# A change to a kernel

A Trainium2 kernel in raw Bass. Each change is traced through the code before it is run; then its result is given, and at the end why.

## The inputs

From the reference program:

~~~python
D_MODEL = 2048
BATCH = 1
SEQ = 256
DEPTH = 1
CHUNK = 64
EPS = 1e-6
S5_GROUPS = 32
S5_GROUP_DIM = 16
S5_WIDTH = S5_GROUPS * S5_GROUP_DIM
S5_STATE = 64
S5_DT_MIN = 1e-3
S5_DT_MAX = 1e-1
HG_HEADS = 6
HG_DK = 128
HG_DV = 128
HG_KEY_WIDTH = HG_HEADS * HG_DK
HG_WIDTH = HG_HEADS * HG_DV
ML_HEADS = 4
ML_DH = 192
ML_WIDTH = ML_HEADS * ML_DH
ML_CONV = 4
MIX_WIDTH = S5_WIDTH + HG_WIDTH + ML_WIDTH
N_BRANCH = 3
FFN_DIM = 5632
FFN_CONV = 3
IN_WIDTHS = (S5_WIDTH,
             HG_KEY_WIDTH, HG_KEY_WIDTH,
             HG_WIDTH, HG_WIDTH,
             ML_WIDTH, ML_WIDTH, ML_WIDTH,
             ML_HEADS, ML_HEADS,
             N_BRANCH * D_MODEL)
IN_TOTAL = 12040
_first_inputs = first_inputs
_narrow_inputs = first_inputs
MLA_HEADS = 8
Q_LORA = 512
KV_LORA = 512
QK_NOPE = 128
QK_ROPE = 64
V_DIM = 128
ROPE_THETA = 10000.0
Q_BLOCK = 128
DIL_HEADS = 8
DIL_DIM = 128
DIL_PATTERNS = ((128, 1), (512, 4), (2048, 16))
DIL_BLOCK = 64
N_BRANCH_2 = 2
def setup_inputs(seed=0):
    out = dict(first_inputs(seed))
    for name, value in second_inputs(seed + 1).items():
        if name != "x":
            out[name + "_2"] = value
    return out
def setup_inputs(seed=0):
    import zlib
    import numpy as np
    out = dict(_drawn_inputs(seed))
    spreads = {}
    factors = {'g_mix_2': 8.0,
     'b_gate_2': 8.0,
     'g_cq_2': 8.0,
     'w_uq_2': 8.0,
     'g_ckv_2': 8.0,
     'w_ukv_2': 6.286,
     'g_q_nope_2': 8.0,
     'g_q_rope_2': 8.0,
     'g_k_nope_2': 8.0,
     'g_k_rope_2': 8.0,
     'g_q_dil_2': 64.0,
     'g_k_dil_2': 64.0,
     'w_o_mla_2': 6.285,
     'g_ffn_2': 29.765}
    for name, (base, spread) in spreads.items():
        noise = np.random.default_rng([zlib.crc32(name.encode()), seed]).standard_normal(out[name].shape)
        drawn = base * np.exp(spread * noise) if base else spread * noise
        out[name] = __import__('jax').numpy.asarray(drawn.astype(out[name].dtype))
    for name, factor in factors.items():
        out[name] = (out[name] * factor).astype(out[name].dtype)
    return out
~~~

## The kernel

This version passes the check below. Parts that the changes do not touch are left out, as marked.

~~~python
from contextlib import ExitStack
import numpy as np
# ... lines 3 to 8 stand in the diff
AX = mybir.AxisListType
P = 128
T = 256
TB = T // P
D = 2048
KT = D // P
# ... lines 15 to 20 stand in the diff
HG = 6
ML = 4
ML_DH = 192
ML_TILES = 6
# ... lines 25 to 30 stand in the diff
TWO_PI = 2 * np.pi
# ... lines 32 to 45 left out
U0, CX0, F0, O0, Q0, OG0 = 0, 4, 10, 16, 22, 28
# ... lines 47 to 52 left out
class Count:
    def __init__(self, sem):
        self.sem, self.base, self.i, self.per, self.k = sem, 0, None, 0, 0
    def add(self, n=1):
        self.k += n
    def value(self):
        if self.i is None or self.per == 0:
            return self.base + self.k
        return self.i * self.per + (self.base + self.k)
    def enter(self, i, per):
        self.base, self.k, self.i, self.per = self.base + self.k, 0, i, per
    def leave(self, rounds):
# ... lines 65 to 106 stand in the diff
        w_if = sb("w_if", [P, KT, 8])
# ... lines 108 to 114 left out
        xrs = sb("xrs", [P, T])
# ... lines 116 to 132 stand in the diff
        PD = tiles(W + 18 * T, 6)
        PO = arena[:, W + 24 * T:W + 27 * T].rearrange("p (h c) -> p h c", h=HG)
# ... lines 135 to 137 left out
        SR = tiles(W, S5_STATES)
        SI = tiles(OG0 * T, S5_STATES)
# ... lines 140 to 146 stand in the diff
        QN, QR, KN = tiles(66 * T, 8), tiles(74 * T, 4), tiles(78 * T, 8)
        VM = arena[:, 86 * T:94 * T].rearrange("p (b h c) -> p b h c", b=TB, c=P)
        SQ, MS, RS = tiles(94 * T, 8), tiles(102 * T, 8), tiles(110 * T, 8)
        band = tiles(118 * T, 6)
# ... lines 151 to 156 left out
        bank = [ctx.enter_context(nc.psum_tensor(f"bank{i}", [P, 2, T], F32)) for i in range(8)]
        bank_row = [b[:].rearrange("p a t -> p (a t)") for b in bank]
# ... lines 159 to 164 stand in the diff
        hmask_landed, band_landed, x_stored = sem("hmask_landed"), sem("band_landed"), sem("x_stored")
        ones_set = sem("ones_set")
        dve_chain, act_chain = sem("dve_chain"), sem("act_chain")
        norm_squared, norm_summed = sem("norm_squared"), sem("norm_summed")
        norm_mean, norm_rooted, norm_done = sem("norm_mean"), sem("norm_rooted"), sem("norm_done")
        conv_ready, conv_act, qk_ready = sem("ml_conv_ready"), sem("ml_conv_act"), sem("ml_qk_ready")
        if_summed, rows_abs, rows_log, rows_ready, rows_thr = (sem("ml_if_summed"), sem("ml_rows_abs"),
                                                               sem("ml_rows_log"), sem("ml_rows_ready"),
# ... lines 173 to 175 left out
        ml_den, ml_rden, ml_num, ml_h = sem("ml_den"), sem("ml_rden"), sem("ml_num"), sem("ml_h")
        ml_done = sem("ml_done")
        hg_x, hg_scored, hg_taken, hg_out, hg_kept = (sem("hg_x"), sem("hg_scored"), sem("hg_taken"),
                                                      sem("hg_out"), sem("hg_kept"))
        hg_done = sem("hg_done")
        lb_arg, lb_exp = sem("hg_bound_arg"), sem("hg_bound_exp")
        s5_arg, s5_fn = sem("s5_arg"), sem("s5_function")
        s5_fed, s5_in, s5_states = sem("s5_fed"), sem("s5_input_kept"), sem("s5_states")
# ... lines 184 to 189 stand in the diff
        at_bias, at_sum = sem("at_bias"), sem("at_biased")
        block = ctx.enter_context(nc.Block())
        def v(name, n=0, rows_=P):
            c = VAT[name] + n
            return vec[0:rows_, c:c + 1]
# ... lines 195 to 199 left out
        NORMS = [
# ... lines 201 to 218 left out
            dict(src=xT, sq=hT, ms=xms, rs=xrs, groups=all_tiles(hT, KT), n=D),
# ... lines 220 to 226 stand in the diff
                s, _, before, _, _ = units.next(False)
                if not isinstance(before, int) or before > 0:
                    sp.wait_ge(consumed[s], before)
                sp.dma_start(ring[:, s, 0:cols], src).then_inc(landed[s], 16)
            def stream(src, rounds, cols=UNIT):
                with sp.Fori(0, rounds) as i:
                    units.enter(i, drained=0)
# ... lines 234 to 256 left out
            stream(t["w_out"], 4)
# ... lines 258 to 265 stand in the diff
            for j in range(3):
# ... lines 267 to 272 stand in the diff
            stream(t["w_up2"], 22)
            stream(t["w_down2"], 16, DOWN * P)
            for b in range(2):
                sp.wait_ge(down_drained[b], 1 + 2 * KT // 2)
            sp.dma_start(out, xT[:]).then_inc(x_stored, 16)
# ... lines 278 to 284 stand in the diff
            norm = [0]
            def mm(o, lhsT, rhs, first=True, last=True):
                return nc.tensor.matmul(o, lhsT, rhs, start=first, stop=last)
            def take():
                s, there, _, _, _ = units.next(False)
                pe.wait_ge(landed[s], there)
                return s
            def unit(body):
                s, there, _, _, free = units.next()
                pe.wait_ge(landed[s], there)
# ... lines 295 to 306 stand in the diff
                return last
# ... lines 308 to 313 left out
            def drained_all():
                for s, n in units.all_drained():
                    pe.wait_ge(s, n)
            def sum_squares():
# ... lines 318 to 320 left out
                for g, parts in enumerate(n["groups"]):
                    for k, (one, sq) in enumerate(parts):
                        last = mm(bank[4 + g // 2][:, g % 2], one, sq, k == 0, k == len(parts) - 1)
# ... lines 324 to 353 stand in the diff
                    last = mm(bank[7][0:ML, g], w_if[:, k, g * ML:(g + 1) * ML], hT[:, k], k == 0, k == KT - 1)
# ... lines 355 to 457 left out
            last.then_inc(consumed[s], 1)
# ... lines 459 to 463 left out
                return last
# ... lines 465 to 483 stand in the diff
            sum_squares()
            banks_back()
            def latent(src):
                def body(s):
                    for o in range(4):
                        for k in range(4):
                            c = (o * 4 + k) * P
                            last = mm(bank[s if o < 2 else 4 + s][:, o % 2], ring[:, s, c:c + P], src[:, k],
                                      k == 0, k == 3)
                    return last
# ... lines 494 to 553 left out
                return last
# ... lines 555 to 569 stand in the diff
            def link(ins):
                ins.then_inc(act_chain, 1)
                chain.add()
                act.wait_ge(act_chain, chain.value())
            def drain(body):
# ... lines 575 to 586 stand in the diff
                n = NORMS[norm[0]]
                norm[0] += 1
                if norm[0] > 1:
                    act.wait_ge(norm_done, norm[0] - 1)
# ... lines 591 to 597 left out
            def drained_all():
                for s, n in units.all_drained():
                    act.wait_ge(s, n)
# ... lines 601 to 606 stand in the diff
            act.wait_ge(s5_arg, 1)
            A(s5c[:, 7], s5c[:, 1], ACT.Exp)
            act.wait_ge(lb_arg, 1)
# ... lines 610 to 621 stand in the diff
                        return A(G[:, at + m], bank[s][:, 0], ACT.Sigmoid)
                    return A(G[:, bass.ds(m + at, 1)], bank[s][:, 0:1], ACT.Sigmoid)
                rounds(n, body)
            act.wait_ge(conv_ready, 1)
            A(CA, CA, ACT.Silu).then_inc(conv_act, 1)
# ... lines 627 to 629 left out
            for dst, scale in ((QH, 1.0), (KH, ML_DH ** -0.5)):
                s, _, _, there, _ = units.next(False)
# ... lines 632 to 665 left out
            _s, _, _, last_fed, _ = units.next(False)
# ... lines 667 to 678 left out
            s, _, _, there, _ = units.next(False)
            act.wait_ge(consumed[s], there)
# ... lines 681 to 698 stand in the diff
            square()
# ... lines 700 to 706 stand in the diff
                                     bank[s][:, :, 0:P], ACT.Copy))
            drained_all()
# ... lines 709 to 712 left out
            def two_banks(a, b):
                def body(s):
                    A(a, bank[s][:], ACT.Copy)
                    return A(b, bank[4 + s][:], ACT.Copy)
                return body
            def tokens(j):
                def body(s):
                    A(VM[:, 0, 4 * j:4 * j + 4].rearrange("p h c -> p (h c)"), bank_row[s], ACT.Copy)
                    return A(VM[:, 1, 4 * j:4 * j + 4].rearrange("p h c -> p (h c)"), bank_row[4 + s], ACT.Copy)
# ... lines 722 to 730 left out
            at = 0
# ... lines 732 to 738 left out
            for h in range(2 * HEADS):
# ... lines 740 to 754 left out
                if HEADS <= h < 2 * HEADS - 2:
                    A(BS[h % 2], band[:, 0:2], ACT.Copy, scale=SLOPES[h + 2 - HEADS]).then_inc(at_bias, 1)
# ... lines 757 to 761 left out
                    act.wait_ge(at_out, h - 1)
# ... lines 763 to 785 stand in the diff
            def link(ins):
                ins.then_inc(dve_chain, 1)
                chain.add()
                dve.wait_ge(dve_chain, chain.value())
            def stt(o, a, s, b, op0=M, op1=M, **kw):
# ... lines 791 to 796 stand in the diff
                dve.wait_ge(norm_summed, norm[0])
                G_ = len(n["groups"])
                one = n["ms"] is xms
                ms, rs = (n["ms"][:], n["rs"][:]) if one else (n["ms"], n["rs"])
# ... lines 801 to 814 left out
            def normalise(dst, src, gain):
                rs = reciprocal_root()
                for k in range(KT):
                    last = stt(dst[:, k], src[:, k], v(gain, k), rs)
                last.then_inc(norm_done, 1)
            def drained_all():
                for s, n in units.all_drained():
                    dve.wait_ge(s, n)
            def skip(n, kept=True):
                units.skip(n * RING, kept)
            V.memset(ones[:], 1.0).then_inc(ones_set, 1)
            for b in range(2):
# ... lines 827 to 836 stand in the diff
            dve.wait_ge(s5_fn, 1)
# ... lines 838 to 881 left out
            link(tt(ci, ci, den))
# ... lines 883 to 888 stand in the diff
                link(V.tensor_scalar(o, x, w[3], w[4], M, ADD))
                for j in range(1, 4):
                    last = stt(o[:, j:], x[:, 0:T - j], w[3 - j], o[:, j:], M, ADD)
# ... lines 892 to 897 stand in the diff
            link(V.tensor_scalar(rows[:, 3], bank[7][0:ML, 1], v("b_fg", 0, ML), None, ADD))
            stt(rows[:, 0], rows[:, 3], -1.0, rows[:, 3], M, MAX).then_inc(rows_abs, 1)
# ... lines 900 to 938 left out
            rs = reciprocal_root()
# ... lines 940 to 984 left out
            rs = reciprocal_root()
# ... lines 986 to 1021 left out
            s, _, _, there, _ = units.next(False)
            dve.wait_ge(consumed[s], there)
# ... lines 1024 to 1026 left out
            last.then_inc(s5_pre, 1)
# ... lines 1028 to 1041 stand in the diff
                    chain.enter(i, per)
                    body(i)
                units.leave(n)
                chain.leave(n)
            def gated(parts):
# ... lines 1047 to 1054 stand in the diff
                            x = bank[b + s][:, half:half + 1]
                            gate = g[:, bass.ds(n + at, 1)]
                            if m == 0:
                                link(tt(o, gate, x))
                            else:
                                link(tt(tmp, gate, x))
                                last = tt(o, o, tmp, ADD)
                                if m < len(parts) - 1:
                                    link(last)
                        last.then_inc(drained[s], 1)
# ... lines 1065 to 1091 stand in the diff
                        def w(c):
                            return vec[:, bass.ds(n * 4 + (VAT["ffn_conv"] + c), 1)]
                        link(V.tensor_scalar(o, x, w(2), w(3), M, ADD))
                        link(stt(o[:, 1:], x[:, 0:T - 1], w(1), o[:, 1:], M, ADD))
                        stt(o[:, 2:], x[:, 0:T - 2], w(0), o[:, 2:], M, ADD).then_inc(drained[s], 1)
                    dve.wait_ge(drained[s], free + 1)
                    pairs.add()
# ... lines 1099 to 1112 stand in the diff
            drained_all()
            for src, gain in ((CQ, "g_cq"), (CKV, "g_ckv")):
                rs = reciprocal_root()
                for k in range(4):
                    last = stt(src[:, k], src[:, k], v(gain, k), rs[:, 0])
                last.then_inc(norm_done, 1)
# ... lines 1119 to 1130 left out
            def heads(x, gain):
                rs = reciprocal_root()
# ... lines 1133 to 1135 left out
            rs = reciprocal_root()
# ... lines 1137 to 1145 left out
            rs = reciprocal_root()
# ... lines 1147 to 1155 left out
            for h in range(2 * HEADS):
# ... lines 1157 to 1175 left out
                for b in range(TB):
# ... lines 1177 to 1196 stand in the diff
    from concourse.bass_utils import run_bass_kernel_spmd as _run
# ... lines 1198 to 1215 left out
def host_layout(g):
    a = {}
    w = g["w_in"][0]
    at = np.cumsum([0, 512, 768, 768, 768, 768, 768, 768, 768, 4, 4])
# ... lines 1220 to 1225 left out
        for n, (_, lo, hi, e) in enumerate(PIECES[h]):
# ... lines 1227 to 1259 left out
    def put(name, cols, rows=P):
# ... lines 1261 to 1311 left out
    band = np.zeros((P, 6, T), np.float32)
    band[:, 0:2] = away.reshape(2, P, T).transpose(1, 0, 2)
    band[:, 2:4] = cover.reshape(2, P, T).transpose(1, 0, 2)
    band[:, 4] = np.tile(np.cos(ang), (4, 1))
    band[:, 5] = np.tile(np.sin(ang), (4, 1))
    a["band"] = band
    return a
~~~

## The check

Each version is built for the chip and then run in the instruction-level simulator with its race detector on. The run must end, and the outputs must be finite and agree with the reference within bounds. A version can fail by a data race, a semaphore race, a deadlock, NaN or inf, wrong values, a read of memory that it has not written, or a refusal by the build. The simulator fills memory that was never written with NaN and refuses most reads of bytes that still belong to an earlier tile. The race detector takes semaphore waits and drains, with what follows from them, as order. Queue order serves between TensorE's matmuls and transposes, except in the row-tile case below; on another engine it does not order a compute instruction's write after an earlier compute instruction's read, whatever the distance. It also counts as data races, when nothing orders them, two engines on one PSUM bank and 32-partition quadrant, reads included; two matmuls from different row tiles of one tiling mode into one bank and quadrant; and two Pool instructions in which different Q7 cores both read or both write the same 16 partitions, the cores being counted from each operand's start partition. A wait on an engine's compute instruction covers its earlier compute instructions. Most reads of SBUF or PSUM bytes last written under another tensor's name are refused, padding included.

## Change 1, to the kernel above

~~~diff
--- before.py
+++ after.py
@@ -3,6 +3,7 @@
 import concourse.bass as bass
 from concourse import mybir
 F32 = mybir.dt.float32
+R32 = mybir.dt.float32r
 I32 = mybir.dt.int32
 ALU = mybir.AluOpType
 ACT = mybir.ActivationFunctionType
@@ -15,6 +16,7 @@
 EPS = 1e-6
 RING = 4
 UNIT = KT * P
+AHEAD = 2
 S5_TILES = 4
 S5_STATES = 16
 S5_STEPS = 8
@@ -25,6 +27,7 @@
 FF = 5632
 FF_TILES = FF // P
 DOWN = FF_TILES // 4
+SPLIT_UP = 34
 HEADS = 8
 SLOPES = [2.0 ** -(h + 1) for h in range(HEADS)]
 MASKED = -1e30
@@ -65,42 +68,46 @@
         assert self.k == self.per, (self.k, self.per)
         self.base, self.k, self.i, self.per = self.base + self.per * rounds, 0, None, 0
 class Units:
-    def __init__(self, landed, consumed, drained):
+    def __init__(self, landed, rounded, lowered, consumed, drained):
         self.pos = 0
-        self.landed = [Count(s) for s in landed]
-        self.consumed = [Count(s) for s in consumed]
-        self.drained = [Count(s) for s in drained]
-    def next(self, drained=True):
+        self.landed, self.rounded, self.lowered, self.consumed, self.drained = (
+            [Count(s) for s in sems] for sems in (landed, rounded, lowered, consumed, drained))
+    def next(self, drained=True, split=False):
         s = self.pos % RING
         self.pos += 1
         self.landed[s].add(16)
         before, free = self.consumed[s].value(), self.drained[s].value()
         self.consumed[s].add()
+        if split:
+            self.rounded[s].add()
+            self.lowered[s].add()
         if drained:
             self.drained[s].add()
         return s, self.landed[s].value(), before, self.consumed[s].value(), free
-    def enter(self, i, turns=1, drained=1):
-        for c in self.landed:
-            c.enter(i, 16 * turns)
-        for c in self.consumed:
-            c.enter(i, turns)
-        for c in self.drained:
-            c.enter(i, turns * drained)
+    def enter(self, i, turns=1, drained=1, split=0):
+        for counts, per in ((self.landed, 16), (self.rounded, split), (self.lowered, split),
+                            (self.consumed, 1), (self.drained, drained)):
+            for c in counts:
+                c.enter(i, per * turns)
     def leave(self, n):
-        for c in self.landed + self.consumed + self.drained:
+        for c in self.landed + self.rounded + self.lowered + self.consumed + self.drained:
             c.leave(n)
-    def skip(self, n, drained=True):
+    def skip(self, n, drained=True, split=False):
         for _ in range(n):
-            self.next(drained)
+            self.next(drained, split)
     def all_drained(self):
         return [(c.sem, c.value()) for c in self.drained]
 def build(nc, t, out):
     with ExitStack() as ctx:
         def sb(name, shape, dt=F32):
             return ctx.enter_context(nc.sbuf_tensor(name, shape, dt))
+        def alias(name, base, shape, at=0):
+            return nc.alloc_sbuf_tensor_at(name, shape, R32, offset=base + at * T * 4)
         ring = sb("ring", [P, RING, UNIT])
+        ring_base = nc.sbuf_base - RING * UNIT * 4
         xT = sb("xT", [P, KT, T])
         hT = sb("hT", [P, KT, T])
+        hT_base = nc.sbuf_base - KT * T * 4
         vec = sb("vec", [P, VCOLS])
         cst = sb("cst", [P, 5, P])
         sel = sb("sel", [ML, ML, P])
@@ -116,17 +123,28 @@
         xtmp = sb("xtmp", [P, T])
         ARENA = nc.sbuf_bytes_remaining // 4 // 16 * 16
         arena = sb("arena", [P, ARENA])
+        arena_base = nc.sbuf_base - ARENA * 4
         def tiles(at, n):
             assert at + n * T <= ARENA, (at + n * T, ARENA)
             return arena[:, at:at + n * T].rearrange("p (k t) -> p k t", t=T)
+        w_low = alias("w_low", ring_base, [P, RING, UNIT])
+        w_high = alias("w_high", arena_base, [P, RING, UNIT], 94)
+        h_low = alias("h_low", hT_base, [P, KT, T])
+        mix_high, mix_low = (alias(f"mix_{n}", arena_base, [P, KT, T], a) for n, a in (("high", 46), ("low", 62)))
+        in2_high, in2_low = (alias(f"in2_{n}", arena_base, [P, KT, T], a) for n, a in (("high", 34), ("low", 50)))
+        out_high = alias("out_high", arena_base, [P, KT, T], 28)
+        out2_high = alias("out2_high", arena_base, [P, KT, T], 18)
+        up_high = alias("up_high", arena_base, [P, KT, T], 78)
+        acts_low = alias("acts_low", arena_base, [P, FF_TILES, T], 0)
+        acts_high = alias("acts_high", arena_base, [P, FF_TILES, T], 44)
         MT = tiles(0, M_TILES)
         VN = arena[:, 34 * T:46 * T].rearrange("p (b h c) -> p b h c", b=TB, c=P)
         G = tiles(46 * T, 48)
         W = 94 * T
-        CA, QH, KH = tiles(W, 6), tiles(W + 6 * T, 6), tiles(W + 12 * T, 6)
+        CA, QH, KH = tiles(78 * T, 6), tiles(W + 6 * T, 6), tiles(W + 12 * T, 6)
         rows = arena[0:ML, W + 18 * T:W + 24 * T].rearrange("p (k t) -> p k t", t=T)
         MB, TH = tiles(W + 24 * T, 4), tiles(W + 28 * T, 4)
-        PM = arena[:, W:W + 6 * T].rearrange("p (h c) -> p h c", h=ML)
+        PM = arena[:, 78 * T:84 * T].rearrange("p (h c) -> p h c", h=ML)
         HH, MSQ, MMS, MRS = CA, QH, KH[:, 0:4], MB
         HK, HPR, HX1 = tiles(W, 6), tiles(W + 6 * T, 6), tiles(W + 12 * T, 6)
         HX0, HF, HQ = MT[:, CX0:CX0 + 6], MT[:, F0:F0 + 6], MT[:, Q0:Q0 + 6]
@@ -140,7 +158,7 @@
         pads = arena[:, W + 16 * T:W + 22 * T].rearrange("p (n c) -> p n c", n=4)
         GA = tiles(W + 24 * T, 4)
         ACTS = tiles(0, FF_TILES)
-        cv = tiles(46 * T, 8)
+        cv = tiles(126 * T, 4)
         P2 = tiles(0, 26)
         VD = arena[:, 26 * T:34 * T].rearrange("p (b h c) -> p b h c", b=TB, c=P)
         G2 = tiles(34 * T, 32)
@@ -159,6 +177,8 @@
         def sem(name):
             return ctx.enter_context(nc.semaphore(name))
         landed = [sem(f"unit_landed{s}") for s in range(RING)]
+        rounded = [sem(f"unit_rounded{s}") for s in range(RING)]
+        lowered = [sem(f"unit_lowered{s}") for s in range(RING)]
         consumed = [sem(f"unit_consumed{s}") for s in range(RING)]
         drained = [sem(f"bank_drained{s}") for s in range(RING)]
         x_landed, vec_landed, cst_landed = sem("x_landed"), sem("vec_landed"), sem("cst_landed")
@@ -184,6 +204,10 @@
         s5_pre, s5_gelu = sem("s5_pre"), sem("s5_gelu")
         s5_gate, s5_done = sem("s5_gate"), sem("s5_done")
         silu_pair, ff_done = sem("silu_pair"), sem("ff_act_done")
+        h_scaled, h_rounded = sem("h_scaled"), sem("h_rounded")
+        h_lowered_pool, h_lowered_vector = sem("h_lowered_by_pool"), sem("h_lowered_by_vector")
+        merged_rounded, merged_lowered = sem("merged_rounded"), sem("merged_lowered")
+        acts_rounded, acts_lowered = sem("acts_rounded"), sem("acts_lowered")
         down_drained = [sem(f"down_drained{b}") for b in range(2)]
         at_scored, at_max, at_exp, at_p = sem("at_scored"), sem("at_max"), sem("at_exp"), sem("at_p")
         at_turned, at_pt, at_out, at_kept = sem("at_turned"), sem("at_pt"), sem("at_out"), sem("at_kept")
@@ -220,7 +244,7 @@
         ]
         @block.sync
         def _(sp):
-            units = Units(landed, consumed, drained)
+            units = Units(landed, rounded, lowered, consumed, drained)
             sp.dma_start(xT[:], t["xT"]).then_inc(x_landed, 16)
             sp.dma_start(vec[:], t["vec"]).then_inc(vec_landed, 16)
             def load(src, cols=UNIT):
@@ -258,8 +282,6 @@
             stream(t["w_up"], 22)
             stream(t["w_down"], 16, DOWN * P)
             stream(t["w_in2"][0:24], 6)
-            sp.wait_ge(norm_done, 6)
-            sp.dma_start(band, t["band"]).then_inc(band_landed, 16)
             for j in (24, 25):
                 load(t["w_in2"][j])
             stream(t["w_in2"][26:34], 2)
@@ -267,6 +289,7 @@
                 load(t["w_uq"][j])
             for j in range(4):
                 load(t["w_ukv"][j])
+            sp.dma_start(band, t["band"]).then_inc(band_landed, 16)
             stream(t["w_in2"][34:66], 8)
             stream(t["w_mix2"], 4)
             stream(t["w_o2"], 4)
@@ -278,7 +301,7 @@
             sp.wait_ge(x_stored, 16)
         @block.tensor
         def _(pe):
-            units = Units(landed, consumed, drained)
+            units = Units(landed, rounded, lowered, consumed, drained)
             down_free = [Count(s) for s in down_drained]
             for c in down_free:
                 c.base = 1
@@ -295,12 +318,51 @@
                 if not isinstance(free, int) or free > 0:
                     pe.wait_ge(drained[s], free)
                 body(s).then_inc(consumed[s], 1)
+            def unit_split(body):
+                s, _, _, _, free = units.next(split=True)
+                pe.wait_ge(lowered[s], units.lowered[s].value())
+                if not isinstance(free, int) or free > 0:
+                    pe.wait_ge(drained[s], free)
+                body(s).then_inc(consumed[s], 1)
             def rounds(n, body):
                 with pe.Fori(0, n) as i:
                     units.enter(i)
                     for j in range(RING):
                         unit(body)
                 units.leave(n)
+            def rounds_split(n, body):
+                with pe.Fori(0, n) as i:
+                    units.enter(i, split=1)
+                    for j in range(RING):
+                        unit_split(body)
+                units.leave(n)
+            def mm3(o, s, c, high, low, first, last):
+                c = slice(c * P, (c + 1) * P)
+                mm(o, w_high[:, s, c], high, first, False)
+                mm(o, w_high[:, s, c], low, False, False)
+                return mm(o, w_low[:, s, c], high, False, last)
+            def project_split(high, low, waits=None):
+                def body(s):
+                    for k in range(KT):
+                        if waits:
+                            waits(k)
+                        last = mm3(bank[s][:, 0], s, k, high[:, k], low[:, k], k == 0, k == KT - 1)
+                    return last
+                return body
+            splits = [0]
+            def after_norm(high, low):
+                n = splits[0]
+                splits[0] += 1
+                def waits(k):
+                    if k == 0:
+                        pe.wait_ge(h_lowered_pool, 2 * n + 1)
+                    if k == 4:
+                        pe.wait_ge(h_lowered_pool, 2 * n + 2)
+                    if k == 8:
+                        pe.wait_ge(h_lowered_vector, 2 * n + 1)
+                    if k == 12:
+                        pe.wait_ge(h_lowered_vector, 2 * n + 2)
+                unit_split(project_split(high, low, waits))
             def project(s):
                 for k in range(KT):
                     last = mm(bank[s][:, 0], ring[:, s, k * P:(k + 1) * P], hT[:, k], k == 0, k == KT - 1)
@@ -324,30 +386,35 @@
                 last.then_inc(norm_summed, 1)
             def banks_back():
                 pe.wait_ge(norm_mean, norm[0])
-            def down():
+            def down(acts_before):
+                pe.wait_ge(acts_lowered, acts_before + SPLIT_UP)
                 with pe.Fori(0, 8) as i:
-                    units.enter(i, turns=2, drained=0)
+                    units.enter(i, turns=2, drained=0, split=1)
                     for c in down_free:
                         c.enter(i, 1)
                     for b in range(2):
                         pe.wait_ge(down_drained[b], down_free[b].value())
                         down_free[b].add()
                         for q in range(4):
-                            s = take()
+                            s, _, _, _, _ = units.next(False, split=True)
+                            pe.wait_ge(lowered[s], units.lowered[s].value())
                             for k in range(DOWN):
-                                last = mm(bank[4 + b][:, 0], ring[:, s, k * P:(k + 1) * P], ACTS[:, q * DOWN + k],
-                                          q == 0 and k == 0, q == 3 and k == DOWN - 1)
+                                n = q * DOWN + k
+                                if n == SPLIT_UP:
+                                    pe.wait_ge(acts_lowered, acts_before + SPLIT_UP + 1)
+                                last = mm3(bank[4 + b][:, 0], s, k, acts_high[:, n], acts_low[:, n],
+                                           n == 0, n == FF_TILES - 1)
                             last.then_inc(consumed[s], 1)
                 units.leave(8)
                 for c in down_free:
                     c.leave(8)
             pe.wait_ge(ones_set, 1)
             sum_squares()
-            pe.wait_ge(norm_done, 1)
-            for j in range(10):
-                unit(project)
+            after_norm(mix_high, mix_low)
+            for j in range(9):
+                unit_split(project_split(mix_high, mix_low))
             rounds(3, project_tokens)
-            rounds(6, project)
+            rounds_split(6, project_split(mix_high, mix_low))
             pe.wait_ge(cst_landed, 48)
             for g in range(2):
                 for k in range(KT):
@@ -465,19 +532,20 @@
             pe.wait_ge(s5_done, 1)
             rounds(4, branches)
             drained_all()
-            rounds(4, project)
+            pe.wait_ge(merged_lowered, KT)
+            rounds_split(4, project_split(out_high, h_low))
             sum_squares()
-            pe.wait_ge(norm_done, 4)
-            rounds(22, project)
-            pe.wait_ge(ff_done, FF_TILES)
-            down()
+            after_norm(up_high, h_low)
+            for j in range(3):
+                unit_split(project_split(up_high, h_low))
+            rounds_split(21, project_split(up_high, h_low))
+            down(0)
             sum_squares()
             banks_back()
             sum_squares()
-            pe.wait_ge(norm_done, 6)
-            rounds(6, project)
-            unit(project)
-            unit(project)
+            after_norm(in2_high, in2_low)
+            unit_split(project_split(in2_high, in2_low))
+            rounds_split(6, project_split(in2_high, in2_low))
             rounds(2, project_tokens)
             sum_squares()
             banks_back()
@@ -555,15 +623,18 @@
             pe.wait_ge(at_kept, 2 * HEADS)
             rounds(4, branches2)
             drained_all()
-            rounds(4, project)
+            pe.wait_ge(merged_lowered, 2 * KT)
+            rounds_split(4, project_split(out2_high, h_low))
             sum_squares()
-            pe.wait_ge(norm_done, 15)
-            rounds(22, project)
+            after_norm(up_high, h_low)
+            for j in range(3):
+                unit_split(project_split(up_high, h_low))
+            rounds_split(21, project_split(up_high, h_low))
             drained_all()
-            down()
+            down(SPLIT_UP + 1)
         @block.scalar
         def _(act):
-            units = Units(landed, consumed, drained)
+            units = Units(landed, rounded, lowered, consumed, drained)
             chain = Count(act_chain)
             norm = [0]
             A = nc.scalar.activation
@@ -575,12 +646,51 @@
                 s, _, _, there, _ = units.next()
                 act.wait_ge(consumed[s], there)
                 body(s).then_inc(drained[s], 1)
-            def rounds(n, body):
+            def rounds(n, body, split=0):
                 with act.Fori(0, n) as i:
                     units.enter(i)
+                    if split:
+                        ahead.enter(i, drained=0, split=1)
                     for j in range(RING):
+                        if split:
+                            round_weights(UNIT)
                         drain(lambda s: body(s, i * RING + j))
                 units.leave(n)
+                if split:
+                    ahead.leave(n)
+            ahead = Units(landed, rounded, lowered, consumed, drained)
+            def round_weights(cols):
+                s, there, _, _, _ = ahead.next(False, split=True)
+                act.wait_ge(landed[s], there)
+                A(w_high[:, s, 0:cols], ring[:, s, 0:cols], ACT.Copy).then_inc(rounded[s], 1)
+            def round_rounds(n, cols):
+                with act.Fori(0, n) as i:
+                    ahead.enter(i, drained=0, split=1)
+                    for j in range(RING):
+                        round_weights(cols)
+                ahead.leave(n)
+            splits = [0]
+            def round_input(high):
+                for g in range(4):
+                    act.wait_ge(h_scaled, 4 * splits[0] + g + 1)
+                    A(high[:, 4 * g:4 * g + 4], hT[:, 4 * g:4 * g + 4], ACT.Copy).then_inc(h_rounded, 1)
+                splits[0] += 1
+            merged = Count(merged_rounded)
+            def round_merged(n, high):
+                s, _, _, _, free = units.next()
+                act.wait_ge(drained[s], free + 1)
+                A(high[:, bass.ds(n, 1)], hT[:, bass.ds(n, 1)], ACT.Copy).then_inc(merged_rounded, 1)
+            def merge(high):
+                with act.Fori(0, 3) as i:
+                    units.enter(i)
+                    for j in range(RING):
+                        round_merged(i * RING + j, high)
+                units.leave(3)
+                ahead.skip(units.pos + RING - ahead.pos, False)
+                for j in range(RING):
+                    if j >= RING - AHEAD:
+                        round_weights(UNIT)
+                    round_merged(3 * RING + j, high)
             def skip(n, turns=1, kept=True):
                 units.skip(n * RING * turns, kept)
             def square():
@@ -601,6 +711,13 @@
             act.wait_ge(x_landed, 16)
             square()
             root()
+            for j in range(AHEAD):
+                round_weights(UNIT)
+            round_input(mix_high)
+            for j in range(10):
+                if j < 10 - AHEAD:
+                    round_weights(UNIT)
+                drain(lambda s: A(MT[:, U0 + j], bank[s][:, 0], ACT.Copy))
             act.wait_ge(vec_landed, 16)
             c = VAT["log_dt"]
             A(s5c[:, 0], vec[:, c:c + S5_STATES], ACT.Exp).then_inc(s5_fn, 1)
@@ -610,12 +727,19 @@
             A(lb[:, 1], lb[:, 0], ACT.Exp).then_inc(lb_exp, 1)
             A(s5c[:, 8], s5c[:, 4], ACT.Sin)
             A(s5c[:, 9], s5c[:, 6], ACT.Sin).then_inc(s5_fn, 1)
-            for j in range(10):
-                drain(lambda s: A(MT[:, U0 + j], bank[s][:, 0], ACT.Copy))
-            rounds(3, lambda s, n: A(VN[:, :, bass.ds(n, 1)].rearrange("p a b c -> p a (b c)"),
+            rounds(2, lambda s, n: A(VN[:, :, bass.ds(n, 1)].rearrange("p a b c -> p a (b c)"),
                                      bank[s][:, :, 0:P], ACT.Copy))
-            rounds(3, lambda s, n: A(MT[:, bass.ds(n + F0, 1)], bank[s][:, 0:1], ACT.Sigmoid))
-            rounds(3, lambda s, n: A(MT[:, bass.ds(n + Q0, 1)], bank[s][:, 0:1], ACT.Silu))
+            ahead.skip(12, False)
+            for j in range(RING):
+                if j >= RING - AHEAD:
+                    round_weights(UNIT)
+                drain(lambda s: A(VN[:, :, 2 * RING + j], bank[s][:, :, 0:P], ACT.Copy))
+            rounds(3, lambda s, n: A(MT[:, bass.ds(n + F0, 1)], bank[s][:, 0:1], ACT.Sigmoid), split=1)
+            rounds(2, lambda s, n: A(MT[:, bass.ds(n + Q0, 1)], bank[s][:, 0:1], ACT.Silu), split=1)
+            for j in range(RING):
+                if j < AHEAD:
+                    round_weights(UNIT)
+                drain(lambda s: A(MT[:, Q0 + 2 * RING + j], bank[s][:, 0], ACT.Silu))
             def gates(at, n):
                 def body(s, m):
                     if isinstance(m, int):
@@ -681,18 +805,49 @@
             for f in range(S5_TILES):
                 last = A(MT[:, U0 + f], bank[4 + f // 2][:, f % 2], ACT.Sigmoid, bias=v("b_glu", f))
             last.then_inc(s5_gate, 1)
-            skip(8)
+            merge(out_high)
+            round_rounds(4, UNIT)
+            skip(4)
             drained_all()
             square()
             root()
-            with act.Fori(0, 22) as i:
-                units.enter(i)
+            round_input(up_high)
+            acts = Count(ff_done)
+            def round_act(n):
+                A(acts_high[:, bass.ds(n, 1)], ACTS[:, bass.ds(n, 1)], ACT.Copy).then_inc(acts_rounded, 1)
+            def conv_round(i, cols, split):
                 for j in range(2):
                     s, _, _, _, free = units.next()
-                    units.next()
+                    round_weights(cols[2 * j])
                     act.wait_ge(drained[s], free + 1)
                     A(cv[:, 2 * j], cv[:, 2 * j], ACT.Silu).then_inc(silu_pair, 1)
-            units.leave(22)
+                    units.next()
+                    round_weights(cols[2 * j + 1])
+                    acts.add()
+                    if split:
+                        act.wait_ge(ff_done, acts.value())
+                        round_act(i * 2 + j)
+            def conv_rounds(first, n, split):
+                with act.Fori(0, n) as i:
+                    units.enter(i)
+                    ahead.enter(i, drained=0, split=1)
+                    acts.enter(i, 2)
+                    conv_round(i + first if first else i, [UNIT] * RING, split)
+                units.leave(n)
+                ahead.leave(n)
+                acts.leave(n)
+            def last_acts():
+                A(acts_high[:, SPLIT_UP:], ACTS[:, SPLIT_UP:], ACT.Copy).then_inc(acts_rounded, 1)
+            conv_rounds(0, SPLIT_UP // 2, True)
+            conv_rounds(SPLIT_UP // 2, 21 - SPLIT_UP // 2, False)
+            conv_round(21, [UNIT] * 2 + [DOWN * P] * 2, False)
+            act.wait_ge(ff_done, FF_TILES)
+            last_acts()
+            round_rounds(15, DOWN * P)
+            for j in range(2):
+                round_weights(DOWN * P)
+            for j in range(AHEAD):
+                round_weights(UNIT)
             skip(16, kept=False)
             for b in range(2):
                 act.wait_ge(down_drained[b], 1 + KT // 2)
@@ -700,7 +855,8 @@
             root()
             square()
             root()
-            rounds(6, lambda s, n: A(P2[:, bass.ds(n, 1)], bank[s][:, 0:1], ACT.Copy))
+            round_input(in2_high)
+            rounds(6, lambda s, n: A(P2[:, bass.ds(n, 1)], bank[s][:, 0:1], ACT.Copy), split=1)
             for j in (24, 25):
                 drain(lambda s: A(P2[:, j], bank[s][:, 0], ACT.Copy))
             rounds(2, lambda s, n: A(VD[:, :, bass.ds(n, 1)].rearrange("p a b c -> p a (b c)"),
@@ -763,23 +919,44 @@
                 A(p, bank[6][:], ACT.Copy).then_inc(at_pt, 1)
                 act.wait_ge(at_out, h + 1)
                 A((OA if h < HEADS else QD)[:, h % HEADS], bank[7][:, 0], ACT.Copy).then_inc(at_kept, 1)
-            skip(8)
+            merge(out2_high)
+            round_rounds(4, UNIT)
+            skip(4)
             drained_all()
             square()
             root()
-            with act.Fori(0, 22) as i:
-                units.enter(i)
+            round_input(up_high)
+            def gate_round(i, cols, split):
                 for j in range(2):
                     s, _, _, there, _ = units.next()
                     su, _, _, _, used = units.next()
+                    round_weights(cols[2 * j])
                     act.wait_ge(consumed[s], there)
                     act.wait_ge(drained[su], used)
                     A(cv[:, 2 * j], bank[s][:, 0], ACT.Silu).then_inc(drained[s], 1)
-            units.leave(22)
+                    round_weights(cols[2 * j + 1])
+                    if split:
+                        act.wait_ge(drained[su], used + 1)
+                        round_act(i * 2 + j)
+            def gate_rounds(first, n, split):
+                with act.Fori(0, n) as i:
+                    units.enter(i)
+                    ahead.enter(i, drained=0, split=1)
+                    gate_round(i + first if first else i, [UNIT] * RING, split)
+                units.leave(n)
+                ahead.leave(n)
+            gate_rounds(0, SPLIT_UP // 2, True)
+            gate_rounds(SPLIT_UP // 2, 21 - SPLIT_UP // 2, False)
+            gate_round(21, [UNIT] * 2 + [DOWN * P] * 2, False)
+            drained_all()
+            last_acts()
+            round_rounds(15, DOWN * P)
+            for j in range(2):
+                round_weights(DOWN * P)
         @block.vector
         def _(dve):
             V = nc.vector
-            units = Units(landed, consumed, drained)
+            units = Units(landed, rounded, lowered, consumed, drained)
             chain = Count(dve_chain)
             norm = [0]
             M, ADD, SUB, MAX, MIN = ALU.mult, ALU.add, ALU.subtract, ALU.max, ALU.min
@@ -791,6 +968,35 @@
                 return V.scalar_tensor_tensor(out=o, in0=a, scalar=s, in1=b, op0=op0, op1=op1, **kw)
             def tt(o, a, b, op=M):
                 return V.tensor_tensor(o, a, b, op)
+            ahead = Units(landed, rounded, lowered, consumed, drained)
+            def lower_weights(cols):
+                s, _, _, _, _ = ahead.next(False, split=True)
+                dve.wait_ge(rounded[s], ahead.rounded[s].value())
+                tt(w_low[:, s, 0:cols], ring[:, s, 0:cols], w_high[:, s, 0:cols].bitcast(F32), SUB)\
+                    .then_inc(lowered[s], 1)
+            def lower_rounds(n, cols):
+                with dve.Fori(0, n) as i:
+                    ahead.enter(i, drained=0, split=1)
+                    for j in range(RING):
+                        lower_weights(cols)
+                ahead.leave(n)
+            splits = [0]
+            def normalise_split(gain, high, low):
+                rs = reciprocal_root()
+                for k in range(KT):
+                    last = stt(hT[:, k], xT[:, k], v(gain, k), rs)
+                    if k % 4 == 3:
+                        last.then_inc(h_scaled, 1)
+                if splits[0] == 0:
+                    lower_weights(UNIT)
+                for g in (2, 3):
+                    c = slice(4 * g, 4 * g + 4)
+                    dve.wait_ge(h_rounded, 4 * splits[0] + g + 1)
+                    last = tt(low[:, c], hT[:, c], high[:, c].bitcast(F32), SUB)
+                    last.then_inc(h_lowered_vector, 1)
+                dve.wait_ge(h_lowered_pool, 2 * splits[0] + 2)
+                splits[0] += 1
+                V.tensor_copy(xtmp[:, 0:1], rs[:, 0:1]).then_inc(norm_done, 1)
             def reciprocal_root():
                 n = NORMS[norm[0]]
                 norm[0] += 1
@@ -827,10 +1033,9 @@
                 V.memset(small[:, b], 0.0).then_inc(down_drained[b], 1)
             dve.wait_ge(vec_landed, 16)
             dve.wait_ge(x_landed, 16)
-            rs = reciprocal_root()
-            for k in range(KT):
-                last = stt(hT[:, k], xT[:, k], v("mix_norm", k), rs)
-            last.then_inc(norm_done, 1)
+            normalise_split("mix_norm", mix_high, mix_low)
+            for j in range(9):
+                lower_weights(UNIT)
             c = VAT["lam_re"]
             lr, li = vec[:, c:c + S5_STATES], vec[:, c + S5_STATES:c + 2 * S5_STATES]
             dt_, e_, th, kk, r1, kc, r2, mag, sn, cs, den, cr, ci, nci, t1, am1 = (s5c[:, j] for j in range(16))
@@ -883,6 +1088,7 @@
             link(V.tensor_scalar(nci, ci, -1.0, None, M))
             units.skip(10)
             drained_all()
+            ahead.skip(12, False)
             for k in range(ML_TILES):
                 x, o = MT[:, CX0 + k], CA[:, k]
                 w = [v("ml_conv", 5 * k + j) for j in range(5)]
@@ -892,6 +1098,7 @@
                     if k < ML_TILES - 1 or j < 3:
                         link(last)
             last.then_inc(conv_ready, 1)
+            lower_rounds(6, UNIT)
             skip(9)
             dve.wait_ge(if_summed, 1)
             link(V.tensor_scalar(rows[:, 2], bank[7][0:ML, 0], v("b_ig", 0, ML), None, ADD))
@@ -1028,14 +1235,17 @@
             units.next(False)
             dve.wait_ge(s5_gate, 1)
             tt(MT[:, U0:U0 + 4], MT[:, U0:U0 + 4], GA).then_inc(s5_done, 1)
-            def rounds(n, body):
+            def rounds_split(n, body):
                 with dve.Fori(0, n) as i:
                     units.enter(i)
+                    ahead.enter(i, drained=0, split=1)
                     for j in range(RING):
                         s, _, _, there, _ = units.next()
+                        lower_weights(UNIT)
                         dve.wait_ge(consumed[s], there)
                         body(s, i * RING + j).then_inc(drained[s], 1)
                 units.leave(n)
+                ahead.leave(n)
             def looped(n, per, body):
                 with dve.Fori(0, n) as i:
                     units.enter(i)
@@ -1047,8 +1257,10 @@
                 def body(i):
                     for j in range(RING):
                         s, _, _, there, _ = units.next()
+                        if i is None and j >= RING - AHEAD:
+                            lower_weights(UNIT)
                         dve.wait_ge(consumed[s], there)
-                        n = i * RING + j
+                        n = (3 if i is None else i) * RING + j
                         o = hT[:, bass.ds(n, 1)]
                         tmp = xtmp[:].rearrange("p (k t) -> p k t", k=1)
                         for m, (g, at, b, half) in enumerate(parts):
@@ -1065,27 +1277,39 @@
                 return body
             def add_residual(s, n):
                 return tt(xT[:, bass.ds(n, 1)], xT[:, bass.ds(n, 1)], bank[s][:, 0:1], ADD)
-            def down():
-                with dve.Fori(0, 8) as i:
-                    units.enter(i, turns=2, drained=0)
+            def down(after):
+                def turn(i, cols):
                     for b in range(2):
                         for q in range(4):
                             s, _, _, there, _ = units.next(False)
+                            if cols[4 * b + q]:
+                                lower_weights(cols[4 * b + q])
                         dve.wait_ge(consumed[s], there)
                         n = i * 2 + b
                         tt(xT[:, bass.ds(n, 1)], xT[:, bass.ds(n, 1)], bank[4 + b][:, 0:1], ADD)\
                             .then_inc(down_drained[b], 1)
-                units.leave(8)
-            looped(4, 4 * 4, gated([(G, 0, 0, 0), (G, 16, 0, 1), (G, 32, 4, 0)]))
-            rounds(4, add_residual)
+                with dve.Fori(0, 7) as i:
+                    units.enter(i, turns=2, drained=0)
+                    ahead.enter(i, turns=2, drained=0, split=1)
+                    turn(i, [DOWN * P] * 8)
+                units.leave(7)
+                ahead.leave(7)
+                turn(7, [DOWN * P] * 6 + [after] * AHEAD)
+            def merge(parts):
+                body = gated(parts)
+                looped(3, (2 * len(parts) - 2) * RING, body)
+                ahead.skip(units.pos + RING - ahead.pos, False)
+                body(None)
+            merge([(G, 0, 0, 0), (G, 16, 0, 1), (G, 32, 4, 0)])
+            rounds_split(4, add_residual)
             drained_all()
-            normalise(hT, xT, "ffn_norm")
+            normalise_split("ffn_norm", up_high, h_low)
             pairs = Count(silu_pair)
-            def conv_pairs(i):
-                pairs.enter(i, 2)
+            def conv_pairs(i, cols):
                 for j in range(2):
                     for half in range(2):
                         s, _, _, there, free = units.next()
+                        lower_weights(cols[2 * j + half])
                         dve.wait_ge(consumed[s], there)
                         n = i * RING + (2 * j + half)
                         o, x = cv[:, 2 * j + half], bank[s][:, 0]
@@ -1099,14 +1323,24 @@
                     dve.wait_ge(silu_pair, pairs.value())
                     tt(ACTS[:, bass.ds(i * 2 + j, 1)], cv[:, 2 * j:2 * j + 1], cv[:, 2 * j + 1:2 * j + 2])\
                         .then_inc(ff_done, 1)
-            looped(22, 8, conv_pairs)
-            pairs.leave(22)
-            down()
+            with dve.Fori(0, 21) as i:
+                units.enter(i)
+                ahead.enter(i, drained=0, split=1)
+                chain.enter(i, 8)
+                pairs.enter(i, 2)
+                conv_pairs(i, [UNIT] * RING)
+            units.leave(21)
+            ahead.leave(21)
+            chain.leave(21)
+            pairs.leave(21)
+            conv_pairs(21, [UNIT] * 2 + [DOWN * P] * 2)
+            down(UNIT)
             for b in range(2):
                 dve.wait_ge(down_drained[b], 1 + KT // 2)
             normalise(xT, xT, "final_norm")
             dve.wait_ge(norm_done, 5)
-            normalise(hT, xT, "g_mix")
+            normalise_split("g_mix", in2_high, in2_low)
+            lower_rounds(6, UNIT)
             skip(6)
             units.skip(2)
             skip(2)
@@ -1177,20 +1411,65 @@
                     last = V.tensor_scalar(e[:, b], e[:, b], m[:, 4 + b:5 + b], None, M)
                 last.then_inc(at_p, 1)
             skip(5)
-            looped(4, 4 * 2, gated([(G2, 0, 0, 0), (G2, 16, 0, 1)]))
-            rounds(4, add_residual)
+            merge([(G2, 0, 0, 0), (G2, 16, 0, 1)])
+            rounds_split(4, add_residual)
             drained_all()
-            normalise(hT, xT, "g_ffn")
-            with dve.Fori(0, 22) as i:
-                units.enter(i)
+            normalise_split("g_ffn", up_high, h_low)
+            def gate_pairs(i, cols):
                 for j in range(2):
+                    lower_weights(cols[2 * j])
+                    lower_weights(cols[2 * j + 1])
                     sg, _, _, _, gate_free = units.next()
                     s, _, _, there, _ = units.next()
                     dve.wait_ge(consumed[s], there)
                     dve.wait_ge(drained[sg], gate_free + 1)
                     tt(ACTS[:, bass.ds(i * 2 + j, 1)], cv[:, 2 * j:2 * j + 1], bank[s][:, 0:1]).then_inc(drained[s], 1)
-            units.leave(22)
-            down()
+            with dve.Fori(0, 21) as i:
+                units.enter(i)
+                ahead.enter(i, drained=0, split=1)
+                gate_pairs(i, [UNIT] * RING)
+            units.leave(21)
+            ahead.leave(21)
+            gate_pairs(21, [UNIT] * 2 + [DOWN * P] * 2)
+            down(0)
+        @block.gpsimd
+        def _(pool):
+            splits, merged, acts = [0], Count(merged_rounded), Count(acts_rounded)
+            def lower(low, whole, high):
+                return nc.gpsimd.tensor_tensor(low, whole, high.bitcast(F32), ALU.subtract)
+            def lower_input(high, low):
+                for g in range(2):
+                    c = slice(4 * g, 4 * g + 4)
+                    pool.wait_ge(h_rounded, 4 * splits[0] + g + 1)
+                    lower(low[:, c], hT[:, c], high[:, c]).then_inc(h_lowered_pool, 1)
+                splits[0] += 1
+            def lower_merged(high):
+                with pool.Fori(0, KT) as i:
+                    merged.enter(i, 1)
+                    merged.add()
+                    pool.wait_ge(merged_rounded, merged.value())
+                    c = bass.ds(i, 1)
+                    lower(h_low[:, c], hT[:, c], high[:, c]).then_inc(merged_lowered, 1)
+                merged.leave(KT)
+            def lower_acts():
+                with pool.Fori(0, SPLIT_UP) as i:
+                    acts.enter(i, 1)
+                    acts.add()
+                    pool.wait_ge(acts_rounded, acts.value())
+                    c = bass.ds(i, 1)
+                    lower(acts_low[:, c], ACTS[:, c], acts_high[:, c]).then_inc(acts_lowered, 1)
+                acts.leave(SPLIT_UP)
+                acts.add()
+                pool.wait_ge(acts_rounded, acts.value())
+                lower(acts_low[:, SPLIT_UP:], ACTS[:, SPLIT_UP:], acts_high[:, SPLIT_UP:]).then_inc(acts_lowered, 1)
+            lower_input(mix_high, mix_low)
+            lower_merged(out_high)
+            lower_input(up_high, h_low)
+            lower_acts()
+            lower_input(in2_high, in2_low)
+            lower_merged(out2_high)
+            lower_input(up_high, h_low)
+            lower_acts()
 _OUT = (P, KT, T)
 def kernel(**inputs):
     import concourse.bacc as _bacc
~~~

### Trace

1. Hunks in the diff's order.
   - Constants: `R32`, `AHEAD = 2`, `SPLIT_UP = 34`.
   - `Count`/`Units`: each slot gains `rounded` and `lowered` counts, and `next`, `enter` and `skip` take `split`.
   - Aliases: `w_low` over `ring`, `w_high` at arena tiles 94 to 126, `h_low` over `hT`. The high and low inputs sit at 46, 62, 34, 50, 28, 18 and 78, and the activations at 0 and 44. `CA` and `PM` move to 78, and `cv` to 126.
   - Semaphores: eight for the slots, eight for inputs, merged tiles and activations.
   - Sync: the band load moves behind the `w_ukv` loads and loses its `norm_done` wait.
   - Tensor: `mm3` with three products. Waits move from `landed` to `lowered`.
   - Scalar: `ahead`, `round_weights`, `merge`, `conv_round`, `gate_round`, and `round_rounds`.
   - Vector: `lower_weights`, `normalise_split`, a new `down`, and `merge`.
   - Pool: a new block that subtracts inputs, merged tiles and activations.

2. Weight handshake for one slot. Scalar does `act.wait_ge(landed[s], there)`, reads `ring`, writes `w_high` and increments `rounded`. Vector waits for `rounded`, reads `ring` and `w_high`, writes `w_low` over the same bytes and increments `lowered`. Tensor waits for `lowered` and increments `consumed`. Sync waits for `consumed` before the next load. Everything rests on the `landed` threshold on Scalar, because Tensor no longer waits on `landed` for split units and Vector never does. With a right threshold the ring of waits is closed, and the names agree: `ring` is read before `w_low` replaces it.

3. First phase, number of units. Scalar: 2 before the input, 8 in the ten drains (10 in all). Then `rounds(2)` takes eight token units, `ahead.skip(12, False)` passes all twelve, and 2 more are rounded. `rounds(3, split)` gives 12, `rounds(2, split)` gives 8, and the tail 2, so 24. Vector: 1 + 9 = 10, then `lower_rounds(6)` = 24. Tensor: 1 + 9, then `rounds_split(6)` = 24. The three agree. Slot at the skip: 10 % 4 = 2, and 22 % 4 = 2.

4. Operands. Pool's subtraction reads and writes SBUF only, which the Trainium skill's GPSIMD page allows. Each instruction starts at partition 0, so each core keeps its own partitions. Vector's in-place `w_low` has the same element positions for input and output. `tensor_tensor` has no 2-port mode by the Vector page, so halves are not reordered.

5. Band move. The band occupies tiles 118 to 124, inside `w_high` slot 3 (118 to 126). Can it land while Tensor still reads slot 3? The split units of the second input are 1 + 1 + 24 = 26. Eight token units and the `w_uq` and `w_ukv` loads come before the band in Sync's queue. Each load waits for the unit four earlier, so slot 3's last split unit is already consumed. This closes with `sp.wait_ge(consumed[s], before)`.

6. Arena space. `cv` reaches tile 130, or 133,120 bytes. `VCOLS` and several allocations are left out, so the total cannot be formed. The builder's assertion in `tiles` would guard it.

7. The merge on Scalar. The new line is `ahead.skip(units.pos + RING - ahead.pos, False)`. Is `pos` the true number of units? `next` does `self.pos += 1` while a loop body is traced once. `leave(n)` reads `for c in ...: c.leave(n)` and never touches `pos`. So a `Fori` of n trips adds 4 to `pos` but 4n units to the counts. `Count.leave` does add `self.per * rounds`, so the counts themselves are true.

8. Running `pos` against truth on Scalar.
   - After ten drains: `units` 10 / 10, `ahead` 10 / 10 (pos / true).
   - `rounds(2)`: `units` 14 / 18. `ahead.skip(12)`: `ahead` 22 / 22.
   - Four drains: `units` 18 / 22, `ahead` 24 / 24.
   - `rounds(3, split)`: `units` 22 / 34, `ahead` 28 / 36.
   - `rounds(2, split)`: `units` 26 / 42, `ahead` 32 / 44.
   - Tail: `units` 30 / 46, `ahead` 34 / 46.

9. Let the middle part, with lines left out, add X to `units.pos` and Y true units. The old printed class offers nothing that makes a loop add more than its traced length to `pos`, so X is at most Y. `merge` then runs `Fori(0, 3)`: `units` becomes 34 + X / 58 + Y. The skip is 34 + X + 4 - 34 = X + 4 units. The skip needed to reach the first `w_out` unit is 58 + Y + 4 - 46 = Y + 16. It is short by at least 12 units, three turns of every slot, and by more for each gate loop of several trips. Every shortage is a multiple of four, so the slot index stays right and no assertion sees it.

10. What follows in `round_weights(UNIT)` at j = 2? Slot 0 is chosen, and `there` is at least 48 below the value that `landed[0]` reaches when w_out unit 0 has landed. That threshold belongs to a load at least three turns old, so it is already met. Scalar's last ordering event is `act.wait_ge(drained[s], free + 1)` for merged tile 13. It implies that slot 0 of merge unit 12 was consumed. That is exactly what lets Sync issue the DMA of `w_out` unit 0 into `ring[:, 0]`. The DMA write and Scalar's read of `ring[:, 0]` then have no order between them.

11. Could another wait order them? Tensor's `unit_split` waits for `lowered` and `drained`, Vector's `lower_weights` for `rounded` only, and Pool uses none of them. No wait for the true `landed` value of that unit stands on any engine before the read. By the DMA page, the full increment of 16 is what proves that data has landed. The shortage also stays in `ahead.landed` through `round_rounds(4, UNIT)`, where slots are read early again.

12. Vector has the same `ahead.skip` expression. There `lower_weights` uses only `rounded`, which `skip(..., False)` without `split` leaves unchanged, and the slot is right modulo four. It inherits the fault through Scalar but adds no missing count of its own.

13. Deadlock before that point? Thresholds that are too low cannot block Scalar. `rounded` and `lowered` totals agree (10 + 24 each), and Pool's first input needs `h_rounded` 1 and 2, which Scalar gives after `h_scaled`. No stop is visible before the merge.

14. Weighing. The short skip is certain on every schedule. From the first merge's tail on, Scalar reads a ring slot that a weight DMA may still be writing. Stale weights would also give wrong values, but the race detector meets the unordered pair first. Space and the left-out overlaps remain minor doubts. The forecast is a data race on `ring` between the `w_out` load and Scalar's rounding copy.

Verdict before the run: it fails with a data race (chance of passing: 8 in 100).

### Result

The version failed with a data race.

~~~text
RaceCondition: Single-core race (core 0)
READ(ring) without proper synchronization with prior op WRITE(ring) that updates unit_landed1 to 480, but this READ only waited on unit_landed1 >= 464. The prior op is SDMA packets on HWDGE queue of SP (qSPDynamicHW) engines 0,1,2,3,4,5,6,7,8,9,10,11,12,13,14,15 (#123 on engine 0).
Prior Instruction I-300 :  SP DMACopy out=[dt.float32@ring_set+2048:[[8192, 128], [1, 2048]], R64[SP_bcreg0_lo:SP_bcreg0_hi]] in=[dt.float32@in_w_out_set:R[SP_tmp_298][[2048, 128], [1, 2048]], R64[SP_bcreg0_lo:SP_bcreg0_hi]] queue=qSPDynamicHW mode=Copy oob_is_err=True cce_op=AluOpType.bypass single_packet=False ant_dge_precooked=True  update:S[unit_landed1]+=16
Current Instruction I-6831 : ACT Activation wait:S[unit_landed1]>=352 out=[dt.float32r@w_high_50_set+2048:[[8192, 128], [1, 2048]]] in=[dt.float32@ring_set+2048:[[8192, 128], [1, 2048]], 0, 1, 0] func=ActivationFunctionType.Copy  update:S[unit_rounded1]++1
~~~

## Trying a fix

Steps 7 to 10 found this: `ahead.skip` uses traced, not executed, units. The Activation waits for 352 on `unit_landed1`, eight turns below the `w_out` load's 480; 464 is the preceding load. The first slot read is likely 1, not step 10's 0. `Units.leave` must count all trips.

~~~diff
--- before.py
+++ after.py
@@ -86,4 +86,5 @@
         return s, self.landed[s].value(), before, self.consumed[s].value(), free
     def enter(self, i, turns=1, drained=1, split=0):
+        self.entered = self.pos
         for counts, per in ((self.landed, 16), (self.rounded, split), (self.lowered, split),
                             (self.consumed, 1), (self.drained, drained)):
@@ -91,4 +92,5 @@
                 c.enter(i, per * turns)
     def leave(self, n):
+        self.pos += (self.pos - self.entered) * (n - 1)
         for c in self.landed + self.rounded + self.lowered + self.consumed + self.drained:
             c.leave(n)
~~~

`units.pos` and `ahead.pos` then count executed units, so both merges on Scalar and on Vector skip to the first `w_out` or `w_o2` unit and the rounding copy waits for 480. A loop body takes a multiple of four units, so slots stay as they were. The remaining risk is a second fault behind this one, such as `w_high` over arena tiles that the left-out branch code still reads; the left-out loops likely pair `enter` and `leave`. Chance of passing: 70 in 100.

The patched version passed the check.

The run confirms that executed-unit positions remove the reported race and that no second fault stops the simulator; the patched version was not run on a chip. The patch cures the fault: Scalar now waits for the load that it reads. No overlap or part of the change is given up. The shared `leave` also corrects the second `merge` and Vector's skip, whose wrong length no wait on Vector used. That slot 1 is read first is a guess at left-out units.

## Why change 1 failed

The deciding rule comes from the code's counts: a position may stand in for a count of units only if leaving a loop scales it as `Count.leave` scales the semaphore counts. The DMA page of the Trainium skill adds that only the full increment proves landing.

Before the change the printed class used `pos` only modulo RING, which whole turns leave alone, and Tensor waited for `landed` itself before it read a slot. A chip could round old or partly landed weights too (not run).

The trace in hindsight. Steps 7 to 11 decided it, and the cause is the reported one. Step 10's "Slot 0 is chosen" rested on left-out units: the message names slot 1, and whether slot 0 was read before it in that tail is not shown. Its "at least 48 below" holds: the reported gap is 128. That implies a skip short by 32 units, so step 9's "at least 12" holds as a bound, with 20 more lost in the left-out middle. The patched version leaves the band move and the aliases as they were, so the doubts of steps 5 and 6 caused no failure in the simulator.

To carry over. When a change computes a skip from a position counter that is advanced while a loop body is traced, check that leaving the loop scales that counter as it scales the semaphore counts. A shortage of whole ring turns keeps the slot right but makes the landed threshold stale.
